# A change to a kernel

A Trainium2 kernel in raw Bass. Each change is traced through the code before it is run; then its result is given, and at the end why.

## The inputs

From the reference program:

~~~python
D_MODEL = 1024
BATCH = 1
SEQ = 256
DEPTH = 2
SSM_GROUPS = 32
SSM_GROUP_CH = 16
SSM_WIDTH = SSM_GROUPS * SSM_GROUP_CH
SSM_STATE = 64
DT_MIN = 0.001
DT_MAX = 0.1
N_HEADS = 8
HEAD_DIM = 64
ATTN_WIDTH = N_HEADS * HEAD_DIM
MOBA_BLOCK = 256
MOBA_TOPK = 3
Q_BLOCK = 128
ROPE_THETA = 10000.0
D_IN = SSM_WIDTH + 3 * ATTN_WIDTH + 2 * D_MODEL
N_GROUPS = 4
EXPERTS_PER_GROUP = 8
N_EXPERTS = N_GROUPS * EXPERTS_PER_GROUP
EXPERT_TOPK = 2
D_EXPERT = 512
EXPERT_ROWS = 256
NORM_EPS = 1e-6
kernel_name = "hybrid_s5_moba_hmoe_trunk"
~~~

The reference program's inputs, by name, type and shape:

~~~text
x: float32 [1, 256, 1024]
norm1_g: float32 [2, 1024]
w_in: float32 [2, 1024, 4096]
ssm_a_re: float32 [2, 32, 64]
ssm_a_im: float32 [2, 32, 64]
ssm_log_dt: float32 [2, 32]
ssm_b_re: float32 [2, 32, 64, 16]
ssm_b_im: float32 [2, 32, 64, 16]
ssm_c_re: float32 [2, 32, 16, 64]
ssm_c_im: float32 [2, 32, 16, 64]
ssm_d: float32 [2, 512]
w_glu: float32 [2, 512, 2048]
q_norm_g: float32 [2, 64]
k_norm_g: float32 [2, 64]
w_attn: float32 [2, 512, 1024]
w_out: float32 [2, 1024, 1024]
norm2_g: float32 [2, 1024]
router_w_group: float32 [2, 1024, 4]
router_b_group: float32 [2, 4]
router_w_expert: float32 [2, 1024, 32]
router_b_expert: float32 [2, 32]
w_gate_up: float32 [2, 32, 1024, 1024]
w_down: float32 [2, 32, 512, 1024]
~~~

## The kernel

This version passes the check below. Parts that the changes do not touch are left out, as marked.

~~~python
import math
from contextlib import ExitStack
import numpy as np
import concourse.bass as bass
from concourse import mybir
F32 = mybir.dt.float32
I32 = mybir.dt.int32
U32 = mybir.dt.uint32
ALU = mybir.AluOpType
ACT = mybir.ActivationFunctionType
AX = mybir.AxisListType
P = 128
DEPTH = 2
D = 1024
SEQ = 256
NT = SEQ // P
KC = D // P
HEADS, HD = 8, 64
GROUPS, GCH, NSTATE = 32, 16, 64
TILES = GROUPS * NSTATE // P
QUADS = TILES // 4
HALF = SEQ // 2
TW = HALF + 1
EXPERTS, EGROUPS, EPG = 32, 4, 8
FF = 512
SLOTS = 64
LANE = 32
TRIO = 3
UNITS = (EXPERTS + TRIO - 1) // TRIO
DUO = TRIO * (UNITS - 1)
UNIT_STEPS = 3 * UNITS
SLOT = 4096
RING = 9
OV_BLOCKS = 12
OV_PAIRS = OV_BLOCKS // 2
# ... lines 36 to 41 stand in the diff
ROUND15 = 1.5 * 2.0 ** 8
TWO_PI = 6.2831850
LOG2_E = 1.4426950408889634
LN2_HIGH = 0.693359375
LN2_LOW = 0.6931471805599453 - LN2_HIGH
GELU_C = 0.7978845608028654
GELU_CUBE = 0.044715
ATT_SCALE = HD ** -0.5
CONST = {}
_at = 0
for _name, _n in (("ident", P), ("ones", P), ("upto", P), ("causal", P), ("rope_a", NT * HD),
                  ("rope_b", NT * HD), ("slot", SLOTS), ("lane", P), ("expert", EXPERTS), ("egroup", EXPERTS),
                  ("step", TW), ("ov_limit", EXTRA), ("ov_block", OV_BLOCKS),
                  ("side", 2), ("gside", 2), ("odd_tile", 2), ("eps", 1), ("rank", EXPERTS), ("place", EXPERTS)):
    CONST[_name] = (_at, _at + _n)
    _at += _n
N_CONST = _at
VEC = {"norm1": (0, 8), "norm2": (8, 16), "skip": (16, 20), "a_re": (20, 36), "a_im": (36, 52)}
N_VEC = 52
def constants():
    c = np.zeros((P, N_CONST), np.float32)
    def put(name, value):
        a, b = CONST[name]
        c[:, a:b] = value
    row = np.arange(P)[:, None]
    col = np.arange(P)[None, :]
    put("ident", row == col)
    put("upto", row <= col)
    put("ones", 1.0)
    put("causal", np.where(col <= row, 0.0, -1e30))
    inv = (np.float32(10000.0) ** (-np.arange(0, HD, 2, dtype=np.float32) / np.float32(HD))).astype(np.float32)
    ang = np.arange(SEQ, dtype=np.float32)[:, None] * inv[None, :]
    cos, sin = np.cos(ang).astype(np.float32), np.sin(ang).astype(np.float32)
    a = np.concatenate([cos, cos], 1).reshape(NT, P, HD).transpose(1, 0, 2).reshape(P, -1)
    b = np.concatenate([-sin, sin], 1).reshape(NT, P, HD).transpose(1, 0, 2).reshape(P, -1)
    put("rope_a", a)
    put("rope_b", b)
    put("slot", 1 + np.arange(SLOTS))
    put("lane", 1 + np.arange(P) % LANE + LANE * (np.arange(P) < LANE))
    put("expert", np.arange(EXPERTS))
    put("egroup", 8 - EGROUPS + np.arange(EXPERTS) // EPG)
    put("step", np.arange(TW))
    put("ov_limit", SLOTS * np.arange(EXTRA))
    put("rank", TRIO - 1 - np.arange(EXPERTS) % TRIO)
    put("place", SLOT * (np.arange(EXPERTS) % TRIO))
    put("ov_block", np.arange(OV_BLOCKS) + 1)
    put("side", (row // NSTATE) == np.arange(2)[None, :])
    put("gside", (row // GCH) % 2 == np.arange(2)[None, :])
    put("odd_tile", (row // (2 * GCH)) % 2 == np.arange(2)[None, :])
    put("eps", EPS)
    return c
class Counted:
    def __init__(self, start, per):
        self.start, self.per, self.n = start, per, 0
    def add(self):
        self.n += 1
    def value(self):
        return self.start + self.n
    def next(self):
        self.add()
        return self.value()
    def close(self):
        assert self.n == self.per, (self.n, self.per)
def trunk(nc, x, norm1_g, w_in, ssm_a_re, ssm_a_im, ssm_log_dt, ssm_b_re, ssm_b_im, ssm_c_re, ssm_c_im,
          ssm_d, w_glu, q_norm_g, k_norm_g, w_attn, w_out, norm2_g, router_w_group, router_b_group,
          router_w_expert, router_b_expert, w_gate_up, w_down, consts, out):
    ctx = ExitStack()
    def sb(name, cols, dt=F32):
        return ctx.enter_context(nc.sbuf_tensor(name, [P, cols], dt))[:]
    per, ahead = {}, {}
    def signal(name, times=1, start=0):
        sem = ctx.enter_context(nc.semaphore(name))
        per[sem.name], ahead[sem.name] = times, start
        return sem
    def at(sem, rnd, k):
        return rnd * per[sem.name] + k + ahead[sem.name]
    def counted(sem, rnd):
        return Counted(at(sem, rnd, 0), per[sem.name])
    ps = ctx.enter_context(nc.psum_tensor("ps", [P, 8, 512], F32))[:]
    xs = sb("xs", NT * D).rearrange("p (t d) -> p t d", t=NT)
    hT_all = sb("hT", KC * SEQ)
    hT = hT_all.rearrange("p (k s) -> p k s", k=KC)
# ... lines 124 to 163 left out
    left = sb("left", EXPERTS)
    trio_tmp = sb("trio_tmp", NT * EXPERTS)
    trio_max = sb("trio_max", NT * UNITS)
    def const(name):
        a, b = CONST[name]
        return cst[:, a:b]
    def turned(name):
        a, b = VEC[name]
        return vec[:, a:b]
    pool_all = sb("pool_all", 11 * SLOT)
    def slot_cols(i):
        return pool_all[:, SLOT * i:SLOT * (i + 1)]
    def wide_slot(i):
        return slot_cols(i).rearrange("p (k n) -> p k n", n=D)
    def region(start):
        at_ = [start]
        def take(n):
            at_[0] += n
            return pool_all[:, at_[0] - n:at_[0]]
        return take
    a_ = region(4 * SLOT)
    turn_a = a_(2064).rearrange("p (h i t) -> p h i t", h=2, i=8)
    turn_b = a_(2064).rearrange("p (h i t) -> p h i t", h=2, i=8)
    b_tmp = a_(1024).rearrange("p (v i h) -> p v i h", v=4, i=TILES)
    b_exp = a_(1024).rearrange("p (r i g h) -> p r i g h", r=2, i=TILES, g=2)
    c_exp = a_(1024).rearrange("p (r q g s) -> p r q g s", r=2, q=QUADS, g=2)
    a_ = region(4 * SLOT)
    pre = a_(2048).rearrange("p (v i t) -> p v i t", v=4, i=4)
    post = a_(2048).rearrange("p (v i t) -> p v i t", v=4, i=4)
    wst = a_(1024).rearrange("p (v i t) -> p v i t", v=2, i=4)
    y1, y2, y3 = a_(128), a_(128), a_(128)
    qT = a_(1024).rearrange("p (c s) -> p c s", c=4)
    kT = a_(1024).rearrange("p (c s) -> p c s", c=4)
    probs = a_(1024)
    rope_tmp = a_(1024).rearrange("p (w n) -> p w n", w=2)
    rope_k_cols = a_(1024)
    vtok_cols = a_(1024)
    vtok = vtok_cols.rearrange("p (t n) -> p t n", t=NT)
    rms_inv = vtok_cols[:, 0:SEQ]
    exp_tmp = a_(128).rearrange("p (m n) -> p m n", m=4)
    one = a_(48).rearrange("p (m n) -> p m n", m=3)
    diag = a_(NT * P).rearrange("p (t s) -> p t s", t=NT)
    rope_tmp_k = rope_k_cols.rearrange("p (w n) -> p w n", w=2)
    squares = rope_k_cols.rearrange("p (t n) -> p t n", t=NT)
    a_ = region(7 * SLOT)
    uT = a_(1024).rearrange("p (q s) -> p q s", q=QUADS)
    att_gate = a_(2048).rearrange("p (u n) -> p u n", u=4)
    ssm_gate_ = a_(2048).rearrange("p (u n) -> p u n", u=4)
    mix_cols = a_(2048)
    glu_tmp = a_(1024).rearrange("p (u n) -> p u n", u=2)
    raw = mix_cols.rearrange("p (n c) -> p n c", n=4)
    mix = mix_cols.rearrange("p (t d) -> p t d", t=NT)
    junk = mix
    oT = hT[:, 0:4]
    a_ = region(9 * SLOT)
    b_lhs_cols = a_(2048)
    c_lhs_cols = a_(1536)
    cosT = a_(TILES * TW).rearrange("p (i t) -> p i t", i=TILES)
    sinT = a_(TILES * TW).rearrange("p (i t) -> p i t", i=TILES)
    edge = a_(32).rearrange("p (q r i) -> p q r i", q=QUADS, r=2)
    b_lhs = b_lhs_cols.rearrange("p (r o q s) -> p r o q s", r=2, o=2, q=QUADS)
    c_lhs = c_lhs_cols.rearrange("p (v q s) -> p v q s", v=3, q=QUADS)
    b_raw = b_lhs_cols[:, 0:512].rearrange("p (r i h) -> p r i h", r=2, i=TILES)
    c_raw = b_lhs_cols[:, 512:1024].rearrange("p (r q s) -> p r q s", r=2, q=QUADS)
    a_ = region(10 * SLOT + 3 * D)
    xT = xs.rearrange("p t (h c s) -> p t h c s", h=2, c=4)[:, :, 0]
    ybuf = xs.rearrange("p t (h n) -> p t h n", h=2)[:, :, 1]
    back = route_cols.rearrange("p (t s) -> p t s", t=NT)
    match = a_(256)
    pick = match
    backT = a_(256).rearrange("p (t s) -> p t s", t=NT)
    act_buf = rope_cols
    ffT = a_(512).rearrange("p (c s) -> p c s", c=4)
    x_rows = hT_all.rearrange("p (t k q) -> p t k q", t=NT, k=KC)
    x_cols = xs.rearrange("p t (q k) -> p t k q", k=KC)
    act_rows = ffT
    a_ = region(7 * SLOT)
    ov_sel = a_(OV_BLOCKS * NJ).rearrange("p (b j) -> p b j", b=OV_BLOCKS)
# ... lines 242 to 247 stand in the diff
    first_u = [signal(f"first_u{i}", 16) for i in range(2)]
    front_loads = [3, 3, 3, 2, 0, 0, 0, 0, 0, 1, 1]
    unit_loads = [UNITS // 2 + 3, UNITS + 2, UNITS + 1, UNITS, UNITS, UNITS - 1, UNITS - 1, UNITS - 1, UNITS - 2, UNITS // 2, 2]
    landed = [signal(f"landed{i}", 16 * (front_loads[i] + unit_loads[i])) for i in range(RING + 2)]
    tail_in = [signal(f"tail_in{n}", TRIO * 16) for n in range(7)]
    freed = signal("freed", 3)
    ov_landed = signal("ov_landed", 16 * 6 * OV_PAIRS)
    front_used = signal("front_used", FRONT_USES)
    unit_used = signal("unit_used", UNIT_STEPS, UNIT_STEPS)
    ov_used = signal("ov_used", 3 * OV_PAIRS, 1)
    stored = signal("stored", 64)
    act_order, std_ready, rstd_ready = signal("act_order"), signal("std_ready"), signal("rstd_ready", 2)
    x_turned, x_act, x_dve, router_ready = signal("x_turned", 4), signal("x_act", 3), signal("x_dve", 2), signal("router_ready")
    mid_std, mid_rstd = signal("mid_std", 2), signal("mid_rstd", 2)
    diag_ready, hT_mm, spread_mm, spread, hT_ready = signal("diag_ready", 2), signal("hT_mm", 4), signal("spread_mm"), signal("spread"), signal("hT_ready", 8)
    u_mm, uT_ready, k_mm = (signal(n) for n in ("u_mm", "uT_ready", "k_mm"))
    q_raw, k_raw, v_raw = (signal(n, 2) for n in ("q_raw", "k_raw", "v_raw"))
    rope_ready, qk_sq, qk_ss, qk_std = signal("rope_ready"), signal("qk_sq", 4), signal("qk_ss", 2), signal("qk_std", 2)
    qk_inv = signal("qk_inv", 2)
    q_roped, k_roped = signal("q_roped", 2), signal("k_roped", 2)
    qk_turned, qT_ready, kT_ready = signal("qk_turned", 2), signal("qT_ready", 2), signal("kT_ready", 2)
    scored, maxed, exped = signal("scored", 3), signal("maxed", 3), signal("exped", 16)
    p_turned, pT_ready, pv_done, o_ready = signal("p_turned", 3), signal("pT_ready", 6), signal("pv_done", 3), signal("o_ready", 3)
    normed = signal("normed", 6)
    bu_done, scanned, rotated, carried = signal("bu_done", 8), signal("scanned", 8), signal("rotated", 32), signal("carried", 4)
    saved, y_square = signal("saved", 4), signal("y_square", 16)
    y_done, y_ready, gelu_in, gelu_tanh, z_ready = (signal(n, 16 if n == "gelu_tanh" else 8) for n in ("y_done", "y_ready", "gelu_in", "gelu_tanh", "z_ready"))
    gate_mm, gate_out = signal("gate_mm", 6), signal("gate_out", 8)
    glu_mm, glu_tanh, glu_out = signal("glu_mm", 3), signal("glu_tanh", 4), signal("glu_out", 4)
    ya_mm, mixed = signal("ya_mm", 3), signal("mixed", 4)
    mixT_mm, mixT_act, mixT_dve = signal("mixT_mm", 4), signal("mixT_act", 2), signal("mixT_dve", 2)
    wo_done, x_mid, x_sum, x_new = signal("wo_done", 3), signal("x_mid", 4), signal("x_sum", 4), [signal(f"x_new{t}", 2) for t in range(NT)]
    vec_mm, vec_ready = signal("vec_mm"), signal("vec_ready")
    turn_ready, one_ready, turns_ready, tables_ready = signal("turn_ready"), signal("one_ready", 2), signal("turns_ready", 2), signal("tables_ready")
    sin_ready, half_ready = signal("sin_ready", 2), signal("half_ready", 2)
    f_ready, expanded = signal("f_ready"), signal("expanded", 4)
    bt_mm, ct_mm, b_ready, c_ready = signal("bt_mm"), signal("ct_mm"), signal("b_ready", 4), signal("c_ready", 3)
    logits_mm, group_max, group_exp, top_diff, top_exp = (signal(n, k) for n, k in (
        ("logits_mm", NT), ("group_max", 1), ("group_exp", 2), ("top_diff", 1), ("top_exp", 1)))
    assigned = signal("assigned", NT)
    pos_mm, routed, ov_listed = (signal(n) for n in ("pos_mm", "routed", "ov_listed"))
    spared = signal("spared", 2)
    x_rows_ready = signal("x_rows_ready", 2)
    dve_layer, dve_list = signal("dve_layer", 197), signal("dve_list", 25)
    settled = signal("settled")
    pool_layer = signal("pool_layer", 31)
    def pair_signals(prefix, pairs, gathers):
        s = {}
        s["match"] = signal(prefix + "match", gathers)
        for n in ("gathered", "xT"):
            s[n] = signal(prefix + n, 2 * gathers)
        for n in ("back", "tanh", "silu", "h", "ffT_mm", "backT_mm", "ffT", "backT", "y0_mm", "y0", "y1"):
            s[n] = signal(prefix + n, pairs)
        return s
    main, over = pair_signals("m_", UNITS, UNITS), pair_signals("ov_", OV_PAIRS, OV_PAIRS + 2)
    Y_BANK = (2, 2, 2, 2, 2, 2, 2, 7)
    GATE_BANK = (0, 1, 0, 1, 0, 3, 3, 3)
    GLU_BANK = (4, 6, 4, 6)
    WO_BANK = (4, 6)
    LOGIT_BANK = (4, 0)
    def wide(ap, axis, shape):
        return ap.unsqueeze(axis).to_broadcast([P] + list(shape))
    win_d = w_in.rearrange("l (k p) n -> l p k n", p=P)
    wattn_d = w_attn.rearrange("l (k p) n -> l p k n", p=P)
    wglu_d = w_glu.rearrange("l (k p) n -> l p k n", p=P)
    wout_d = w_out.rearrange("l (k p) n -> l p k n", p=P)
    wgu_d = w_gate_up.rearrange("l e (p k) n -> (l e) p k n", p=P)
    wdn_d = w_down.rearrange("l e (p k) n -> (l e) p k n", p=P)
    U0, V0, GS, GA = 0, D, 2 * D, 3 * D
    def flat(ap):
        return ap.rearrange("o p c n -> (o p) c n")
    def expert_part(index, i):
        if i >= 2 * TRIO:
            return flat(wdn_d[bass.ds(index, 1)])
        return flat(wgu_d[bass.ds(index, 1), :, 4 * (i // TRIO):4 * (i // TRIO) + 4, :])
# ... lines 323 to 330 stand in the diff
                sp.dma_start(wide_slot(i), flat(w[one_layer, :, k:k + 4, c:c + D])).then_inc(landed[i], 16)
            def load_glu(i, k):
                sp.dma_start(slot_cols(i).rearrange("p (k n) -> p k n", k=2),
                             flat(wglu_d[one_layer, :, k:k + 2, :])).then_inc(landed[i], 16)
            def load_layer(dst, src):
                sp.dma_start(dst, src).then_inc(layer_in, 16)
            def load_expert(i, index):
                sp.dma_start(wide_slot(i), expert_part(index, i)).then_inc(landed[i], 16)
            def load_setup(dst, src):
                sp.dma_start(dst, src).then_inc(setup_in, 16)
            if l:
                sp.wait_ge(unit_used, at(unit_used, l, -2))
            if l:
                load_rows(0, win_d, 0, U0)
                load_rows(1, win_d, 4, U0)
            else:
                for i in range(2):
                    sp.dma_start(wide_slot(i)[:, :, 0:512], flat(win_d[one_layer, :, 4 * i:4 * i + 4, 0:512])).then_inc(first_u[i], 16)
                sp.dma_start(cst[:, P:], consts[:, P:]).then_inc(const_in, 16)
                for i in range(2):
                    sp.dma_start(wide_slot(i)[:, :, 512:D], flat(win_d[one_layer, :, 4 * i:4 * i + 4, 512:D])).then_inc(landed[i], 16)
            for r, b in enumerate((ssm_b_re, ssm_b_im)):
                load_setup(b_raw[:, r], b[one_layer].rearrange("o (i g) s h -> (o g s) i h", g=2))
            for r, c in enumerate((ssm_c_re, ssm_c_im)):
                load_setup(c_raw[:, r], c[one_layer].rearrange("o (q g) h s -> (o g h) q s", q=QUADS))
            for w, g in enumerate((q_norm_g, k_norm_g)):
                load_setup(qk_gain[:, w], g[one_layer].to_broadcast([P, HD]))
            if l:
                sp.wait_ge(unit_used, at(unit_used, l, -1))
            load_rows(2, win_d, 0, V0)
            load_rows(3, win_d, 4, V0)
            load_layer(router_w[:, :, 0:4], router_w_group[one_layer].rearrange("o (k p) n -> (o p) k n", p=P))
            load_layer(router_w[:, :, 4:36], router_w_expert[one_layer].rearrange("o (k p) n -> (o p) k n", p=P))
            load_layer(router_b[:, 0:4], router_b_group[one_layer].to_broadcast([P, EGROUPS]))
            load_layer(router_b[:, 4:36], router_b_expert[one_layer].to_broadcast([P, EXPERTS]))
            sp.wait_ge(front_used, at(front_used, l, 1))
            load_rows(0, win_d, 0, GS)
            load_rows(1, win_d, 4, GS)
            sp.wait_ge(front_used, at(front_used, l, 2))
            load_rows(2, win_d, 0, GA)
            load_rows(3, win_d, 4, GA)
            sp.wait_ge(front_used, at(front_used, l, 3))
            load_glu(0, 0)
            load_glu(1, 2)
            sp.wait_ge(front_used, at(front_used, l, 4))
            sp.sem_inc(settled, 1)
            load_rows(2, wattn_d, 0, 0)
            load_expert(3, l * EXPERTS)
            sp.wait_ge(y_done, at(y_done, l, 8))
            load_rows(9, wout_d, 0, 0)
            load_rows(10, wout_d, 4, 0)
            sp.wait_ge(pv_done, at(pv_done, l, 3))
            sp.wait_ge(z_ready, at(z_ready, l, 8))
            sp.sem_inc(settled, 1)
            for i in range(4, 7):
                load_expert(i, l * EXPERTS + i % TRIO)
            sp.wait_ge(front_used, at(front_used, l, 5))
            sp.sem_inc(settled, 1)
            for i in range(2):
                load_expert(i, l * EXPERTS + i)
            sp.wait_ge(front_used, at(front_used, l, 6))
            sp.sem_inc(settled, 1)
            load_expert(2, l * EXPERTS + 2)
            sp.wait_ge(mixT_mm, at(mixT_mm, l, 4))
            sp.sem_inc(settled, 1)
            for i in range(7, 9):
                load_expert(i, l * EXPERTS + i % TRIO)
            sp.wait_ge(front_used, at(front_used, l, 7))
            sp.sem_inc(settled, 1)
            sp.dma_start(wide_slot(9), expert_part(l * EXPERTS + DUO, 0)).then_inc(landed[9], 16)
            sp.dma_start(wide_slot(10)[:, 0:3], expert_part(l * EXPERTS + DUO + 1, 0)[:, 0:3]).then_inc(landed[10], 16)
            def load_piece(i, index, a, b, sem):
                sp.dma_start(wide_slot(i)[:, a:b], expert_part(index, i)[:, a:b]).then_inc(sem, 16)
            duo, second = l * EXPERTS + DUO, l * EXPERTS + TRIO
            for n, (part, a, b) in enumerate(((0, 0, 1), (0, 1, 2), (0, 2, 4), (1, 0, 2), (1, 2, 4))):
                if n in (0, 1, 3):
                    sp.wait_ge(freed, at(freed, l, (1, 2, 0, 3)[n]))
                else:
# ... lines 409 to 441 left out
            sp.wait_ge(routed, at(routed, l, 1))
            sp.sem_inc(settled, 1)
            most = sp.value_load(ov_flag[0:1, 0:1], min_val=0, max_val=SEQ)
            with sp.If(most > 0):
                sp.wait_ge(ov_listed, at(ov_listed, l, 1))
                sp.wait_ge(over["match"], at(over["match"], l, 1))
                sp.sem_inc(settled, 1)
                sp.wait_ge(unit_used, at(unit_used, l, 3 * (UNITS - 1)))
                sp.sem_inc(settled, 1)
                with sp.Fori(0, OV_PAIRS) as i:
                    sp.wait_ge(ov_used, at(ov_used, l, i * 3))
                    for e in range(2):
                        expert = sp.value_load(ov_ids[0:1, bass.ds(i * 2 + e, 1)], min_val=0, max_val=EXPERTS - 1)
                        for part in range(3):
                            slot = TRIO * part + e
                            sp.dma_start(wide_slot(slot or 9), expert_part(l * EXPERTS + expert, slot)).then_inc(ov_landed, 16)
                sp.wait_ge(ov_used, at(ov_used, l, 3 * OV_PAIRS))
                sp.sem_inc(settled, 1)
            with sp.Else():
                sp.sem_inc(ov_landed, per[ov_landed.name])
            sp.nop()
            sp.wait_ge(unit_used, at(unit_used, l, 3 * (UNITS - 2) + 1))
            sp.sem_inc(settled, 1)
            for e in (1, 2):
                load_expert(e, last + e)
            for part in (1, 2):
                sp.wait_ge(unit_used, at(unit_used, l, 3 * (UNITS - 2) + part + 1))
                sp.sem_inc(settled, 1)
                for n, (a, b) in enumerate(((0, 2), (2, 3), (3, 4))):
                    if part == 2 and n == 2:
                        break
                    for e in range(TRIO):
                        load_piece(TRIO * part + e, last + e, a, b, tail_in[3 * part - 3 + n])
            for half in range(2):
                c = slice(512 * half, 512 * half + 512)
                for e in range(TRIO):
                    i = 2 * TRIO + e
                    sp.dma_start(wide_slot(i)[:, 3:4, c], expert_part(last + e, i)[:, 3:4, c]).then_inc(tail_in[5 + half], 16)
        for half in range(2):
            c = slice(512 * half, 512 * half + 512)
            for t in range(NT):
                sp.wait_ge(x_new[t], at(x_new[t], DEPTH - 1, half + 1))
            sp.dma_start(out.rearrange("o (t p) d -> p (o t) d", p=P)[:, :, c], xs[:, :, c]).then_inc(stored, 16)
        sp.wait_ge(stored, 16 * 2)
    @block.tensor
    def _(pe):
        def norm(n):
            for k in range(KC):
                if n and k % 4 == 0:
                    for t in range(NT):
                        pe.wait_ge(x_new[t], at(x_new[t], n - 1, k // 4 + 1))
                if n and k == 0:
                    pe.wait_ge(vec_ready, at(vec_ready, n, 1))
                for t in range(NT):
                    mm = pe.transpose(ps[:, k // 2, (k % 2) * SEQ + t * P:(k % 2) * SEQ + (t + 1) * P],
                                      xs[:, t, k * P:(k + 1) * P], const("ident"))
                if k % 2:
                    mm.then_inc(hT_mm, 1)
        def setup_vectors(n):
            pe.wait_ge(rows_in, at(rows_in, n, per[rows_in.name]))
            pe.sem_inc(settled, 1)
            pe.transpose(ps[:, 3 if n else 7, 0:N_VEC], rows[0:N_VEC, :],
                         const("ident")[0:N_VEC, 0:N_VEC]).then_inc(vec_mm, 1)
        def setup_inputs_matrix(l):
            pe.wait_ge(expanded, at(expanded, l, 4))
            pe.wait_ge(q_raw, at(q_raw, l, 2))
            pe.wait_ge(qk_sq, at(qk_sq, l, 2))
            for r in range(2):
                for q in range(QUADS):
                    mm = pe.transpose(ps[:, r, q * P:(q + 1) * P],
                                      b_exp[:, r, 4 * q:4 * q + 4].rearrange("p i g h -> p (i g h)"), const("ident"))
            mm.then_inc(bt_mm, 1)
        def setup_outputs_matrix(l):
            pe.wait_ge(k_raw, at(k_raw, l, 2))
            pe.wait_ge(qk_sq, at(qk_sq, l, 4))
            for r in range(2):
                for q in range(QUADS):
                    mm = pe.transpose(ps[:, 2 + r, q * P:(q + 1) * P],
                                      c_exp[:, r, q].rearrange("p g s -> p (g s)"), const("ident"))
# ... lines 521 to 526 stand in the diff
        for l in range(DEPTH):
            def weights(i, turn):
                pe.wait_ge(landed[i], at(landed[i], l, 16 * (turn + 1)))
            def project_u():
                for k in range(KC):
                    pe.wait_ge(hT_ready, at(hT_ready, l, k + 1))
                    if k % 4 == 0 and l:
                        weights(k // 4, 0)
                    elif k % 4 == 0:
                        pe.wait_ge(first_u[k // 4], 16)
                    for c in range(4):
                        mm = pe.matmul(ps[:, 4 + c // 2, (c % 2) * SEQ:(c % 2 + 1) * SEQ],
                                       wide_slot(k // 4)[:, k % 4, c * P:(c + 1) * P], hT[:, k],
                                       start=(k == 0 and c % 2 == 0), stop=(k == KC - 1), skip_group_check=True)
                mm.then_inc(u_mm, 1)
            def spread_rms():
                pe.wait_ge(diag_ready, at(diag_ready, l, 2))
                for t in range(NT):
                    mm = pe.matmul(ps[:, 6, t * P:(t + 1) * P], const("ones"), diag[:, t], start=True, stop=True)
                mm.then_inc(spread_mm, 1)
            def project_qk(which):
                if which == "q":
                    pe.wait_ge(hT_ready, at(hT_ready, l, KC))
                bank, slot, col = {"q": (0, 0, 512), "k": (2, 2, 0)}[which]
                for k in range(KC):
                    if k % 4 == 0:
                        weights(slot + k // 4, 0)
                    for t in range(NT):
                        mm = pe.matmul(ps[:, bank + t], hT[:, k, t * P:(t + 1) * P],
                                       wide_slot(slot + k // 4)[:, k % 4, col:col + 512], start=(k == 0), stop=(k == KC - 1))
                mm.then_inc(k_mm if which == "k" else front_used, 1)
            def project_v(t):
                if t == 0:
                    pe.wait_ge(uT_ready, at(uT_ready, l, 1))
                    pe.wait_ge(vec_ready, at(vec_ready, l, 1))
                for k in range(KC):
                    mm = pe.matmul(ps[:, 6 + t], hT[:, k, t * P:(t + 1) * P], wide_slot(2 + k // 4)[:, k % 4, 512:D],
                                   start=(k == 0), stop=(k == KC - 1))
                if t == NT - 1:
                    mm.then_inc(front_used, 1)
            def scan_input(k):
                half, q = divmod(k, 4)
                if k == 0:
                    pe.wait_ge(uT_ready, at(uT_ready, l, 1))
                if k == 0:
                    pe.wait_ge(b_ready, at(b_ready, l, 4))
                if k == 1:
                    pe.wait_ge(v_raw, at(v_raw, l, 2))
                if k >= 2:
                    pe.wait_ge(scanned, at(scanned, l, k - 1))
                for part in range(2):
                    for j in (0, 2, 1, 3):
                        r = slice(64 * (j // 2), 64 * (j // 2) + 64)
                        mm = pe.matmul(ps[:, 4 + 2 * (k % 2) + j // 2, (2 * part + j % 2) * P:(2 * part + j % 2 + 1) * P],
                                       b_lhs[r, part, j % 2, q], uT[r, q, half * HALF:(half + 1) * HALF],
                                       start=True, stop=True)
                mm.then_inc(bu_done, 1)
            def scan_output(k):
                q = k % 4
                if k == 0:
                    pe.wait_ge(c_ready, at(c_ready, l, 3))
                if 1 <= k < 7:
                    pe.wait_ge(y_ready, at(y_ready, l, k))
                pe.wait_ge(rotated, at(rotated, l, 4 * (k + 1)))
                for v in range(4):
                    for j in range(4):
                        mm = pe.matmul(ps[32 * j:32 * j + 32, Y_BANK[k], 0:P],
                                       c_lhs[:, (0, 1, 2, 2)[v], q, 32 * j:32 * j + 32], post[:, v, j],
                                       start=(v == 0), stop=(v == 3), skip_group_check=True)
                mm.then_inc(y_done, 1)
            def turn_heads(w):
                if w == 0:
                    pe.wait_ge(q_roped, at(q_roped, l, 2))
                    pe.wait_ge(gate_out, at(gate_out, l, 5))
                else:
                    pe.wait_ge(k_roped, at(k_roped, l, 2))
                    pe.wait_ge(qT_ready, at(qT_ready, l, 2))
                for t in range(NT):
                    for c in range(4):
# ... lines 606 to 721 left out
            def turn_x(t, half):
                pe.wait_ge(x_mid, at(x_mid, l, 2 * t + half + 1))
                for c in range(4 * half, 4 * half + 4):
                    bank = 1 if t and c >= 6 else 2 * t + half
                    mm = pe.transpose(ps[:, bank, (c % 4) * P:(c % 4 + 1) * P], xs[:, t, c * P:(c + 1) * P], const("ident"))
# ... lines 727 to 746 left out
            def keep_x(t):
                for half in range(2):
                    pe.matmul(ps[:, 4 + 2 * t + half], const("ident"), xs[:, t, 512 * half:512 * half + 512],
# ... lines 750 to 971 left out
    def _(act):
# ... lines 973 to 982 left out
        def norm_squares(n):
            for t in range(NT):
                act.activation(junk[:, t], xs[:, t], ACT.Square, accum_out=ssq[:, t:t + 1]).then_inc(act_order, 1)
# ... lines 986 to 1001 left out
        act.wait_ge(x_in, 32)
        norm_squares(0)
        for l in range(DEPTH):
# ... lines 1005 to 1114 left out
            def x_square(t, half):
                c = slice(512 * half, 512 * half + 512)
                act.activation(rope_cols, xs[:, t, c], ACT.Square, accum_out=mid_ss[:, t, half:half + 1]).then_inc(act_order, 1)
# ... lines 1118 to 1170 left out
            for half in range(2):
                act.wait_ge(x_sum, at(x_sum, l, 2 * half + 1))
                act.copy(xs[:, 0, 512 * half:512 * half + 512], ps[:, 4 + half]).then_inc(x_new[0], 1)
# ... lines 1174 to 1178 left out
    def _(ve):
# ... lines 1180 to 1222 left out
            ve.tensor_scalar(p, r, 1.0 / math.factorial(7), None, ALU.mult).then_inc(dve_layer, 1)
            ve.wait_ge(dve_layer, S.next())
            for m in range(6, 0, -1):
                ve.scalar_tensor_tensor(p, p, 1.0 / math.factorial(m), r, ALU.add, ALU.mult).then_inc(dve_layer, 1)
                ve.wait_ge(dve_layer, S.next())
            return ve.scalar_tensor_tensor(out, p, 1.0, power, ALU.add, ALU.mult)
        def take_vectors(n):
            ve.wait_ge(vec_mm, at(vec_mm, n, 1))
            ve.tensor_copy(vec, ps[:, 3 if n else 7, 0:N_VEC]).then_inc(vec_ready, 1)
            ve.wait_ge(vec_ready, at(vec_ready, n, 1))
        def setup_first(n, S):
            ve.wait_ge(dt_in, at(dt_in, n, 16))
            exp(S, log_dt, log_dt, GROUPS).then_inc(dve_layer, 1)
            ve.wait_ge(dve_layer, S.next())
            a_re, a_im = turned("a_re"), turned("a_im")
            steps = log_dt.rearrange("p (i g) -> p i g", g=2)
            for g in range(2):
                ve.tensor_copy(dt_[64 * g:64 * g + 64], steps[64 * g:64 * g + 64, :, g]).then_inc(dve_layer, 1)
                ve.wait_ge(dve_layer, S.next())
            ve.tensor_tensor(sc0, a_re, dt_, ALU.mult).then_inc(dve_layer, 1)
            ve.wait_ge(dve_layer, S.next())
            ve.tensor_tensor(theta, a_im, dt_, ALU.mult).then_inc(dve_layer, 1)
            ve.wait_ge(dve_layer, S.next())
            ve.tensor_scalar(turns_lo, theta, float(1.0 / (2.0 * np.pi)), None, ALU.mult).then_inc(dve_layer, 1)
            ve.wait_ge(dve_layer, S.next())
            ve.tensor_scalar(sc1, turns_lo, ROUND, ROUND, ALU.add, ALU.subtract).then_inc(dve_layer, 1)
            ve.wait_ge(dve_layer, S.next())
            ve.tensor_tensor(turns_lo, turns_lo, sc1, ALU.subtract).then_inc(dve_layer, 1)
            ve.wait_ge(dve_layer, S.next())
            ve.tensor_scalar(turns_hi, turns_lo, ROUND15, ROUND15, ALU.add, ALU.subtract).then_inc(dve_layer, 1)
            ve.wait_ge(dve_layer, S.next())
            ve.tensor_tensor(turns_lo, turns_lo, turns_hi, ALU.subtract).then_inc(dve_layer, 1)
            ve.wait_ge(dve_layer, S.next())
            ve.tensor_tensor(one[:, 0], turns_hi, turns_lo, ALU.add).then_inc(turn_ready, 1)
            ve.tensor_tensor(den, a_re, a_re, ALU.mult).then_inc(dve_layer, 1)
            ve.wait_ge(dve_layer, S.next())
            ve.tensor_tensor(sc1, a_im, a_im, ALU.mult).then_inc(dve_layer, 1)
            ve.wait_ge(dve_layer, S.next())
            ve.tensor_tensor(den, den, sc1, ALU.add).then_inc(dve_layer, 1)
            ve.wait_ge(dve_layer, S.next())
            ve.reciprocal(den, den).then_inc(dve_layer, 1)
            ve.wait_ge(dve_layer, S.next())
            exp(S, decay, sc0, TILES).then_inc(dve_layer, 1)
            ve.wait_ge(dve_layer, S.next())
            ve.wait_ge(one_ready, at(one_ready, n, 2))
            ve.tensor_tensor(one[:, 2], one[:, 2], one[:, 2], ALU.mult).then_inc(dve_layer, 1)
            ve.wait_ge(dve_layer, S.next())
            ve.tensor_scalar(one[:, 2], one[:, 2], -2.0, 1.0, ALU.mult, ALU.add).then_inc(dve_layer, 1)
            ve.wait_ge(dve_layer, S.next())
            ve.tensor_tensor(a_bar_re, decay, one[:, 2], ALU.mult).then_inc(dve_layer, 1)
            ve.wait_ge(dve_layer, S.next())
            ve.tensor_tensor(a_bar_im, decay, one[:, 1], ALU.mult).then_inc(dve_layer, 1)
            ve.wait_ge(dve_layer, S.next())
            ve.tensor_scalar(sc0, a_bar_re, 1.0, None, ALU.subtract).then_inc(dve_layer, 1)
            ve.wait_ge(dve_layer, S.next())
            ve.tensor_tensor(f_re, sc0, a_re, ALU.mult).then_inc(dve_layer, 1)
            ve.wait_ge(dve_layer, S.next())
            ve.tensor_tensor(sc1, a_bar_im, a_im, ALU.mult).then_inc(dve_layer, 1)
            ve.wait_ge(dve_layer, S.next())
            ve.tensor_tensor(f_re, f_re, sc1, ALU.add).then_inc(dve_layer, 1)
            ve.wait_ge(dve_layer, S.next())
            ve.tensor_tensor(f_re, f_re, den, ALU.mult).then_inc(dve_layer, 1)
            ve.wait_ge(dve_layer, S.next())
            ve.tensor_tensor(f_im, a_bar_im, a_re, ALU.mult).then_inc(dve_layer, 1)
            ve.wait_ge(dve_layer, S.next())
            ve.tensor_tensor(sc1, sc0, a_im, ALU.mult).then_inc(dve_layer, 1)
            ve.wait_ge(dve_layer, S.next())
            ve.tensor_tensor(f_im, f_im, sc1, ALU.subtract).then_inc(dve_layer, 1)
            ve.wait_ge(dve_layer, S.next())
            ve.tensor_tensor(f_im, f_im, den, ALU.mult).then_inc(f_ready, 1)
        def setup_second(n, S):
            for h in range(2):
                ve.wait_ge(half_ready, at(half_ready, n, h + 1))
                b = turn_b[:, h]
                ins = ve.tensor_scalar(cosT[:, 8 * h:8 * h + 8], b, -2.0, 1.0, ALU.mult, ALU.add)
                if h == 0:
                    ins.then_inc(dve_layer, 1)
                    ve.wait_ge(dve_layer, S.next())
                else:
# ... lines 1302 to 1307 stand in the diff
        norm_scale(0)
        for l in range(DEPTH):
            L = counted(dve_layer, l)
            for ap, value in ((glog[:, :, 0:8 - EGROUPS], -BIG), (ov_slot, -1.0), (ov_weight, 0.0), (chosen[:, TRIO * (UNITS - 1):], 1.0)):
                ve.memset(ap, value).then_inc(dve_layer, 1)
                ve.wait_ge(dve_layer, L.next())
            setup_first(l, L)
            ve.wait_ge(spread_mm, at(spread_mm, l, 1))
            ve.tensor_copy(rms_inv, ps[:, 6, 0:SEQ]).then_inc(spread, 1)
            ve.wait_ge(spread, at(spread, l, 1))
            ve.wait_ge(u_mm, at(u_mm, l, 1))
            ve.tensor_tensor(uT, ps[:, 4:6].rearrange("p b (q s) -> p (b q) s", q=2), wide(rms_inv, 1, [QUADS, SEQ]),
                             ALU.mult).then_inc(uT_ready, 1)
            angles(L, 0)
            angles(L, 1)
            setup_second(l, L)
            def head_rms(w):
                ve.wait_ge(qk_sq, at(qk_sq, l, 2 * w + 2))
                ve.tensor_reduce(head_ss[:, 2 * w:2 * w + 2], squares.rearrange("p t (h d) -> p t h d", h=HEADS), AX.X,
                                 ALU.add).then_inc(qk_ss, 1)
                ve.wait_ge(qk_std, at(qk_std, l, w + 1))
                ve.reciprocal(head_ss[:, 2 * w:2 * w + 2], head_rs[:, 2 * w:2 * w + 2]).then_inc(qk_inv, 1)
            head_rms(0)
            head_rms(1)
            def scan(k):
                half, q = divmod(k, 4)
                tiles = slice(4 * q, 4 * q + 4)
                b = 4 + 2 * (k % 2)
                ve.wait_ge(bu_done, at(bu_done, l, k + 1))
                cs, sn = (x[:, tiles, 0:HALF].rearrange("p (b j) t -> p b j t", b=2) for x in (cosT, sinT))
                re, im = (ps[:, b:b + 2, r * SEQ:(r + 1) * SEQ].rearrange("p b (j t) -> p b j t", j=2) for r in range(2))
                out4 = [pre[:, v].rearrange("p (b j) t -> p b j t", b=2) for v in range(4)]
                if k > 0:
                    ve.wait_ge(scanned, at(scanned, l, k))
                for o, x, table in ((0, re, cs), (1, im, sn), (2, im, cs), (3, re, sn)):
                    ve.tensor_tensor(out4[o], x, table, ALU.mult).then_inc(dve_layer, 1)
                    L.add()
                ve.wait_ge(dve_layer, L.value() - 2)
                ve.tensor_tensor(pre[:, 0], pre[:, 0], pre[:, 1], ALU.add).then_inc(dve_layer, 1)
                ve.wait_ge(dve_layer, L.next() - 1)
                ve.tensor_tensor(pre[:, 2], pre[:, 2], pre[:, 3], ALU.subtract).then_inc(dve_layer, 1)
                ve.wait_ge(dve_layer, L.next())
                if k > 0:
                    ve.wait_ge(rotated, at(rotated, l, 4 * k))
                if 0 < k <= 4:
                    ve.wait_ge(saved, at(saved, l, k))
                if half:
                    ve.wait_ge(carried, at(carried, l, q + 1))
                for j in range(4):
                    for r in range(2):
                        first = 0.0 if half == 0 else carry[:, r, 4 * q + j:4 * q + j + 1]
                        ins = ve.tensor_tensor_scan(wst[:, r, j], decay[:, 4 * q + j:4 * q + j + 1].to_broadcast([P, HALF]),
                                                    pre[:, 2 * r, j], first, ALU.mult, ALU.add)
                ins.then_inc(scanned, 1)
            def skip(k):
                half, q = divmod(k, 4)
                ve.wait_ge(y_done, at(y_done, l, k + 1))
                if k > 0:
                    ve.wait_ge(z_ready, at(z_ready, l, k))
                ve.scalar_tensor_tensor(y1, uT[:, q, half * HALF:(half + 1) * HALF], turned("skip")[:, q:q + 1],
                                        ps[:, Y_BANK[k], 0:P], ALU.mult, ALU.add).then_inc(y_ready, 1)
            def softmax_in(b):
                ve.wait_ge(scored, at(scored, l, b + 1))
                if b > 0:
                    ve.wait_ge(pv_done, at(pv_done, l, b))
                bank = (0, 2, 0)[b]
                flat_ps = ps[:, bank:bank + 2].rearrange("p b n -> p (b n)")
                if b == 0:
                    v, w = (z.rearrange("p (s k) -> p s k", s=8) for z in (probs, flat_ps))
                    ve.tensor_tensor(v, w, wide(const("causal"), 1, [8, P]), ALU.add).then_inc(dve_layer, 1)
                    ve.wait_ge(dve_layer, L.next())
                    ve.tensor_reduce(row_max, v, AX.X, ALU.max).then_inc(dve_layer, 1)
                    ve.wait_ge(dve_layer, L.next())
                    n = 8
                else:
                    v, w = (z.rearrange("p (s c k) -> p s c k", s=4, c=2) for z in (probs, flat_ps))
                    ve.tensor_copy(v[:, :, 0], w[:, :, 0]).then_inc(dve_layer, 1)
                    ve.wait_ge(dve_layer, L.next())
                    ve.tensor_tensor(v[:, :, 1], w[:, :, 1], wide(const("causal"), 1, [4, P]), ALU.add).then_inc(dve_layer, 1)
                    ve.wait_ge(dve_layer, L.next())
                    ve.tensor_reduce(row_max[:, 0:4], probs.rearrange("p (s k) -> p s k", s=4), AX.X, ALU.max).then_inc(dve_layer, 1)
# ... lines 1389 to 1445 left out
            def residual(t, half):
# ... lines 1447 to 1451 left out
                ve.scalar_tensor_tensor(xs[:, t, c], ps[:, WO_BANK[t] + half], 0.5, xs[:, t, c], ALU.mult, ALU.add).then_inc(x_mid, 1)
# ... lines 1453 to 1634 left out
            for _ in range(4):
# ... lines 1636 to 1729 left out
            for half in range(2):
                ve.wait_ge(x_sum, at(x_sum, l, 2 * half + 2))
                ve.tensor_copy(xs[:, 1, 512 * half:512 * half + 512], ps[:, 6 + half]).then_inc(x_new[1], 1)
# ... lines 1733 to 1737 left out
    def _(pool):
# ... lines 1739 to 1854 left out
~~~

## The check

Each version is built for the chip and then run in the instruction-level simulator with its race detector on. The run must end, and the outputs must be finite and agree with the reference within bounds. A version can fail by a data race, a semaphore race, a deadlock, NaN or inf, wrong values, a read of memory that it has not written, or a refusal by the build. The simulator fills memory that was never written with NaN and refuses most reads of bytes that still belong to an earlier tile.

## Change 1, to the kernel above

~~~diff
--- before.py
+++ after.py
@@ -36,6 +36,7 @@
 EXTRA = SEQ // SLOTS
 NJ = EXTRA * EXPERTS
 FRONT_USES = 7
+WARM = 5
 EPS = 1e-6
 BIG = 3.0e38
 ROUND = 1.5 * 2.0 ** 23
@@ -242,6 +243,7 @@
     ov_tmp = a_(OV_BLOCKS * NJ).rearrange("p (b j) -> p b j", b=OV_BLOCKS)
     ov_on, ov_cum, ov_v = a_(NJ), a_(NJ), a_(NJ)
     ov_at = a_(OV_BLOCKS)
+    zeroed = signal("zeroed")
     const_in, x_in = signal("const_in", 16), signal("x_in", 32)
     layer_in = signal("layer_in", 5 * 16)
     rows_in, setup_in, dt_in = signal("rows_in", 5 * 16), signal("setup_in", 6 * 16), signal("dt_in", 16)
@@ -323,8 +325,8 @@
     block = ctx.enter_context(nc.Block())
     @block.sync
     def _(sp):
+        sp.dma_start(xs, x.rearrange("o (t p) d -> p (o t) d", p=P)).then_inc(x_in, 16)
         sp.dma_start(const("ident"), consts[:, 0:P]).then_inc(x_in, 16)
-        sp.dma_start(xs, x.rearrange("o (t p) d -> p (o t) d", p=P)).then_inc(x_in, 16)
         for l in range(DEPTH):
             one_layer = bass.ds(l, 1)
             def load_rows(i, w, k, c):
@@ -521,6 +523,9 @@
             mm.then_inc(ct_mm, 1)
         pe.sem_inc(unit_used, ahead[unit_used.name])
         pe.sem_inc(ov_used, ahead[ov_used.name])
+        pe.wait_ge(zeroed, 1)
+        for _ in range(WARM):
+            pe.matmul(ps[:, 6], hT_all[:, 0:P], hT_all[:, P:P + 512], start=True, stop=True)
         pe.wait_ge(x_in, 32)
         norm(0)
         setup_vectors(0)
@@ -1302,6 +1307,7 @@
                     ins.then_inc(tables_ready, 1)
                     ve.wait_ge(sin_ready, at(sin_ready, n, 2))
                     ve.wait_ge(tables_ready, at(tables_ready, n, 1))
+        ve.memset(hT_all[:, 0:P + 512], 0.0).then_inc(zeroed, 1)
         take_vectors(0)
         norm_turned(0, turned("norm1"))
         ve.wait_ge(const_in, 16)
~~~

### Trace

1. Hunks in order.
 - `WARM = 5`: a module constant.
 - `zeroed = signal("zeroed")`: one more semaphore, per 1, start 0.
 - Sync queue: the `xs` load and the `ident` load swap places; both still add 16 to `x_in`.
 - Tensor queue: a wait on `zeroed`, then five matmuls reading `hT_all` columns 0:128 and 128:640 into PSUM bank 6, placed before `pe.wait_ge(x_in, 32)`.
 - Vector queue: a memset of `hT_all[:, 0:640]` that increments `zeroed`, placed before `take_vectors(0)`.

2. The swap. Can some wait be met by the wrong DMA? Both increments target `x_in`, total 32. The Trainium skill (DMA page) says two DMAs sharing a semaphore make any intermediate value meaningless, so a wait for 16 would be unsafe in either order. The printed waits are `pe.wait_ge(x_in, 32)` and `act.wait_ge(x_in, 32)`. At 32 both transfers have landed, whichever was issued first. Waits on `x_in` in the left-out lines cannot be inspected. The destinations, `xs` and the `ident` columns of `cst`, are disjoint, and the later `cst[:, P:]` load begins after `ident`.

3. Operand legality. `hT_all` is `sb("hT", KC * SEQ)`, 8*256 = 2048 fp32 columns. The stationary operand is [128,128] and the moving one is [128,512], ending at column 640, in bounds. The output `ps[:, 6]` is [128,512] fp32 = 2048 bytes, exactly one bank. Contraction is 128 on both sides. The memset writes fp32 into SBUF, and its 640 columns cover both reads exactly, so no NaN byte is read.

4. Is the memset finished before the matmuls read? `ve.memset(...).then_inc(zeroed, 1)` carries the increment on the producing instruction, and `pe.wait_ge(zeroed, 1)` stands ahead of trip 0. Trips 0, 2 and 4 are identical and only read; the same queue wait covers them all. Result: 0*0 sums, each with `start=True, stop=True`, so old bits or data in bank 6 do not enter.

5. Could this wait never be met? Before the memset, the vector block prints only helper definitions, though lines 1180 to 1222 are partly unseen. The memset itself waits for nothing. `take_vectors(0)`, which waits for `vec_mm`, comes after it. The tensor queue thus proceeds to `x_in`, `norm(0)` and `setup_vectors(0)`. No cycle.

6. Can the real write of `hT` overtake the warm reads? `norm_turned(0, ...)` follows `take_vectors(0)`, whose first line is `ve.wait_ge(vec_mm, at(vec_mm, n, 1))`, value 1. That increment sits on a transpose in `setup_vectors(0)`, issued after all five matmuls. The Trainium skill's tensor page says matmuls start and complete in program order, so at `vec_mm` = 1 the five reads are over. The same chain carries the memset's completion (`zeroed`, then tensor queue, then `vec_mm`), so the write after write on the vector engine is ordered too. If the scalar engine were to write part of `hT`, it would need transposed data, from transposes also behind the warm matmuls.

7. Bank 6 neighbours. `norm(0)` writes banks `k // 2`, that is 0 (k=0,1), 1 or 2 in the middle, 3 (k=6,7). `setup_vectors(0)` writes bank 7. The next printed users of bank 6 are `spread_rms` on the same engine with `start=True`, then `ve.tensor_copy(rms_inv, ps[:, 6, 0:SEQ])` behind `spread_mm`. No other engine has a printed access to bank 6 before that. Different row tiles would be a danger, but every warm matmul and `spread_rms` uses the full array.

8. Does anything else occupy `hT_all` at the start? Printed views are `hT`, `oT` and `x_rows`. `junk`, written by `norm_squares(0)`, lies in `pool_all`, a separate tensor. Lines 124 to 163 are left out, so aliases there cannot be read. The first sync loads go to `xs`, `cst` and pool slots.

9. Semaphore count. Adding the printed signals gives 11 `landed`, 7 `tail_in`, 28 in the two pair sets, and about 108 others, roughly 154 with `zeroed`; the skill gives 256. `zeroed` is incremented once and waited once, outside the layer loop, so no second round needs an offset. `dve_layer` stays at 197 because the memset increments `zeroed` instead, leaving `L.close()`-style totals intact.

10. Weighing. No fault was found on the printed lines. The riskiest new access is the warm read of `hT_all` against the later `norm_turned(0)` write; `ve.wait_ge(vec_mm, at(vec_mm, n, 1))` closes it. The remaining doubt is confined to unprinted aliases and early waits. The forecast is that the version will pass.

Verdict before the run: it passes the check (chance of passing: 94 in 100).

### Result

The version passed the check.

## Why change 1 passed

A near version deadlocked:

~~~text
DeadlockException: Deadlock detected!
simulate(): machine quiescent with 49 timeline(s) still parked — deadlock:
  core 0 I-5393: parked on SemWait { wait: SyncWait { sync_type: semaphore, id: 199, ant_name: Some("turn_ready"), wait_mode: sem_ge_imm, wait_value: Some(1), wait_reg: None }, receive_overhead_ns: 8 }
  core 0 I-5979: parked on SemWait { wait: SyncWait { sync_type: semaphore, id: 197, ant_name: Some("vec_mm"), wait_mode: sem_ge_imm, wait_value: Some(1), wait_reg: None }, receive_overhead_ns: 7 }
[cut]
~~~

From that version to this one:

~~~diff
--- before.py
+++ after.py
@@ -1308,7 +1308,7 @@
                     ve.wait_ge(sin_ready, at(sin_ready, n, 2))
                     ve.wait_ge(tables_ready, at(tables_ready, n, 1))
+        ve.memset(hT_all[:, 0:P + 512], 0.0).then_inc(zeroed, 1)
         take_vectors(0)
         norm_turned(0, turned("norm1"))
-        ve.memset(hT_all[:, 0:P + 512], 0.0).then_inc(zeroed, 1)
         ve.wait_ge(const_in, 16)
         norm_scale(0)
~~~

The change could most easily have broken in a wait cycle between the tensor and vector queues. The tensor queue now holds `pe.wait_ge(zeroed, 1)` ahead of `norm(0)` and `setup_vectors(0)`, and the latter issues the transpose that increments `vec_mm`. The vector queue's `take_vectors(0)` begins with `ve.wait_ge(vec_mm, at(vec_mm, n, 1))`. The cycle stays open because `ve.memset(hT_all[:, 0:P + 512], 0.0).then_inc(zeroed, 1)` precedes `take_vectors(0)` and waits for nothing.

In the near version the memset followed `take_vectors(0)` and `norm_turned(0, turned("norm1"))`. I-5979, parked on `vec_mm` at 1, is the wait in `take_vectors(0)`. The partner on `zeroed` is likely in the cut part. I-5393, parked on `turn_ready` at 1, is likely downstream: `setup_first` raises it later on the vector queue.

The rule comes from the code: an increment placed behind a wait in one queue cannot feed what that wait depends on. The data is protected too: the real `hT` write follows `vec_mm`, whose transpose follows the five matmuls, and the Trainium skill's tensor page says matmuls complete in program order.

The trace in hindsight. The forecast was right. Step 5 decided it: it put the memset ahead of `take_vectors(0)` and found "No cycle", the very ordering the near version lacked. Step 6 rightly closed the overwrite of `hT` through `vec_mm`. Recounted, step 9 holds: 11 + 7 + 28 + 108 = 154 printed signals, `zeroed` included; 2048 columns and a read end at column 640 also hold. Steps 2, 5 and 8 leaned on left-out lines for other `x_in` waits, the start of the vector block and aliases of `hT_all`. The pass settles these doubts for the checker only; a chip is not run.

To carry over. When a warm-up on one queue gains a wait on another queue's memset, check that the memset stands before every wait in its own queue that depends on work behind the new wait.
